# A change to a kernel

A Trainium2 kernel in Tile for eight cores. Each change is traced through the code before it is run; then its result is given, and at the end why.

## The inputs

From the reference program:

~~~python
D_MODEL = 1024
BATCH = 1
SEQ = 256
DEPTH = 2
HEAD_DIM = 64
N_GROUPS = 4
GROUP_WIDTH = D_MODEL // N_GROUPS
GROUP_HEADS = GROUP_WIDTH // HEAD_DIM
MIX_WIDTH = N_GROUPS * GROUP_WIDTH
IN_COLS = 9 * GROUP_WIDTH
MOBA_BLOCK = 256
MOBA_TOPK = 3
MOBA_QCHUNK = 16
DILATED_CFGS = ((128, 1), (512, 4), (2048, 16))
BAND = 128
CONV_WIDTH = 31
FFN_CONV_WIDTH = 3
D_FF = 2816
N_MEM = 256
ROPE_THETA = 10000.0
EPS = 1e-6
ATTN_SCALE = HEAD_DIM ** -0.5
kernel_name = 'hybrid_moba_dilated_conformer_block'
_drawn_inputs = setup_float32
def setup_float32(seed: int = 0) -> dict:
    key = jax.random.key(0)
    ks = jax.random.split(key, 24)
    f32 = jnp.float32
    def nrm(k, shape, scale):
        return jax.random.normal(k, shape, f32) * scale
    def gain(k, shape):
        return 1.0 + 0.02 * jax.random.normal(k, shape, f32)
    return {
        'x': nrm(ks[0], (BATCH, SEQ, D_MODEL), 1.0),
        'mem': nrm(ks[1], (BATCH, N_MEM, D_MODEL), 1.0),
        'norm_mix': gain(ks[2], (DEPTH, D_MODEL)),
        'w_in': nrm(ks[3], (DEPTH, D_MODEL, IN_COLS), D_MODEL ** -0.5),
        'q_norm_a': gain(ks[4], (DEPTH, HEAD_DIM)),
        'k_norm_a': gain(ks[5], (DEPTH, HEAD_DIM)),
        'q_norm_b': gain(ks[6], (DEPTH, HEAD_DIM)),
        'k_norm_b': gain(ks[7], (DEPTH, HEAD_DIM)),
        'q_norm_m': gain(ks[8], (DEPTH, HEAD_DIM)),
        'k_norm_m': gain(ks[9], (DEPTH, HEAD_DIM)),
        'mem_norm': gain(ks[10], (DEPTH, D_MODEL)),
        'w_mem_kv': nrm(ks[11], (DEPTH, D_MODEL, 2 * GROUP_WIDTH), D_MODEL ** -0.5),
        'conv_w': nrm(ks[12], (DEPTH, CONV_WIDTH, GROUP_WIDTH), CONV_WIDTH ** -0.5),
        'conv_b': nrm(ks[13], (DEPTH, GROUP_WIDTH), 0.02),
        'conv_ln_g': gain(ks[14], (DEPTH, GROUP_WIDTH)),
        'conv_ln_b': nrm(ks[15], (DEPTH, GROUP_WIDTH), 0.02),
        'w_conv_out': nrm(ks[16], (DEPTH, GROUP_WIDTH, GROUP_WIDTH), GROUP_WIDTH ** -0.5),
        'out_norm': gain(ks[17], (DEPTH, MIX_WIDTH)),
        'w_out': nrm(ks[18], (DEPTH, MIX_WIDTH, D_MODEL), MIX_WIDTH ** -0.5),
        'norm_ffn': gain(ks[19], (DEPTH, D_MODEL)),
        'w_up': nrm(ks[20], (DEPTH, D_MODEL, 2 * D_FF), D_MODEL ** -0.5),
        'ffn_conv_w': nrm(ks[21], (DEPTH, FFN_CONV_WIDTH, 2 * D_FF), FFN_CONV_WIDTH ** -0.5),
        'ffn_conv_b': nrm(ks[22], (DEPTH, 2 * D_FF), 0.02),
        'w_down': nrm(ks[23], (DEPTH, D_FF, D_MODEL), D_FF ** -0.5),
    }
def setup_float32(seed=0):
    import zlib
    import numpy as np
    out = dict(_drawn_inputs(seed))
    spreads = {}
    factors = {'q_norm_a': 7.508,
     'k_norm_a': 6.61,
     'q_norm_b': 7.186,
     'k_norm_b': 6.813,
     'q_norm_m': 5.41,
     'k_norm_m': 5.119,
     'mem_norm': 3.676,
     'conv_ln_g': 4.91,
     'conv_ln_b': 5.162,
     'out_norm': 2.747,
     'norm_ffn': 3.852,
     'ffn_conv_b': 3.697}
    for name, (base, spread) in spreads.items():
        noise = np.random.default_rng([zlib.crc32(name.encode()), seed]).standard_normal(out[name].shape)
        drawn = base * np.exp(spread * noise) if base else spread * noise
        out[name] = __import__('jax').numpy.asarray(drawn.astype(out[name].dtype))
    for name, factor in factors.items():
        out[name] = (out[name] * factor).astype(out[name].dtype)
    return out
def setup_inputs():
    return {k: jnp.asarray(v).astype(jnp.bfloat16) for k, v in setup_float32(0).items()}
~~~

## The kernel

This version passes the check below. Parts that the changes do not touch are left out, as marked.

~~~python
import numpy as np
import ml_dtypes
from concourse import mybir
import concourse.bass as bass
AF = mybir.ActivationFunctionType
ALU = mybir.AluOpType
AX = mybir.AxisListType
ET = mybir.EngineType
f32 = mybir.dt.float32
f16 = mybir.dt.float16
bf = mybir.dt.bfloat16
GROUPS = [list(range(8))]
EPS = 1e-6
NEG = -1e30
LNEXP = "natural_log_exp_and_others"
SILU = "silu_and_others"
GAINS = ("q_norm_a", "k_norm_a", "q_norm_b", "k_norm_b", "q_norm_m", "k_norm_m")
CLAMP = -43.0
DIAG = (22, 31)
def input_shard_spec():
    return {"mem": (None, ("core_a", "core_b", "hbm"), None)}
def _tables():
# ... lines 23 to 33 left out
    for c in (moba, dil):
        b = np.where(c > 0, np.log(np.maximum(c, 1.0)), NEG).astype(np.float32)
        bias.append(np.concatenate([b[0:128, 0:128], b[128:256, :]], 1))
    pick = np.zeros((2, 6, 4, 128), np.float32)
    for c in range(2):
        pick[c, 2 * c, 0] = 0.125
        pick[c, 2 * c + 1, 1] = 1.0
        pick[c, 4, 2] = 0.125
        pick[c, 5, 3] = 1.0
    return np.ascontiguousarray(cs), np.stack(bias), pick.astype(ml_dtypes.bfloat16)
def kernel(tc, ins, outs):
    nc = tc.nc
    V, S, P, T, D = nc.vector, nc.scalar, nc.gpsimd, nc.tensor, nc.sync
    cs_np, bias_np, pick_np = _tables()
    cs_d = nc.inline_tensor(cs_np, name="rope_cs")
    bias_d = nc.inline_tensor(bias_np, name="att_bias")
    pick_d = nc.inline_tensor(pick_np, name="gain_pick")
    id_np = np.concatenate([np.eye(128), -np.full((128, 128), 2.0 ** -8), np.eye(128) - 2.0 ** -8], 1)
    mask_np = np.zeros((128, 40), np.float32)
    for p in range(128):
        mask_np[p, [p // 32, 4 + p // 32, 8 + p % 32]] = 1.0
    mask_d = nc.inline_tensor(mask_np, name="row_masks")
    idb_d = nc.inline_tensor(np.eye(128).astype(ml_dtypes.bfloat16), name="ident_b")
    idh_d = nc.inline_tensor(id_np.astype(np.float16), name="ident_h")
    gate = [None]
    def dma(out, in_, eng=None):
        i = (eng or D).dma_start(out=out, in_=in_)
        for g in gate[0] or ():
            tc.add_manual_dep(i.ins, g.ins.name, mybir.DependencyInfo(mybir.DependencyClass.Sync, mybir.DependencyReason.DATA), reason="order")
        return i
    pid = nc.partition_id()
    selfcol = pid * 64 + (pid // 4) * 512
    memcol = (pid % 4) * 64
    with tc.sbuf_pool(name="sb", bufs=1) as sb, tc.psum_pool(name="pp", bufs=1) as pp, \
            tc.manual_schedule(engines={ET.PE, ET.DVE, ET.Activation, ET.Pool}):
        cnt = [0]
        def ps(bank, shape, dt=f32):
            cnt[0] += 1
            n = int(np.prod(shape[1:]))
            t = pp.tile([128, 512 if dt == f32 else 1024], dt, name=f"bank{bank}_{cnt[0]}", tag=f"bank{bank}")
# ... lines 74 to 79 left out
        def st(shape, dt, name):
            cnt[0] += 1
            return sb.tile(shape, dt, name=f"{name}_{cnt[0]}")
        def sc(shape, dt, name, bufs=1):
            cnt[0] += 1
            return sb.tile(shape, dt, name=f"{name}_{cnt[0]}", tag=name, bufs=bufs)
        def bank_group():
            first = []
            def mm(out, lhsT, rhs, stop=False):
                i = T.matmul(out, lhsT, rhs, start=not first, stop=stop, skip_group_check=True)
                first.append(i)
                return i
            return mm
        def bc_mid(ap, k):
            return ap.unsqueeze(1).to_broadcast([ap.shape[0], k, ap.shape[1]])
        def bc_in(ap, n):
            return ap.unsqueeze(2).to_broadcast([ap.shape[0], ap.shape[1], n])
        act = S.activation
        xm = st([64, 1024], bf, "xm")
        xs = st([128, 2, 1024], bf, "xs")
        idb = st([128, 128], bf, "idb")
        hcon = st([128, 3, 128], f16, "hcon")
        idh, cen0, cen1 = hcon[:, 0, :], hcon[:, 1, :], hcon[:, 2, :]
        cvm = st([16, 2, 128], bf, "cvm")
        cv = st([24, 2, 128], bf, "cv")
        cw = st([62, 2, 128], bf, "cw")
        gr = st([6, 2, 64], bf, "gr")
        pick = st([6, 4, 128], bf, "pick")
        csT = st([128, 2, 2, 64], f32, "csT")
        bias = st([128, 384], f32, "bias")
        masks = st([128, 40], f32, "masks")
        own8, own32 = masks[:, 0:8], masks[:, 8:40]
        fr = st([8, 2, 352], bf, "fr")
        w4 = [st([128, 8, 256], bf, "w4")] * 2
        wkv = [st([128, 8, 128], bf, "wkv")] * 2
        wcv = [st([128, 8, 512], bf, "wcv")] * 2
        wco = [st([128, 2, 256], bf, "wco")] * 2
        wo = [st([128, 8, 1024], bf, f"wo{l}") for l in range(2)]
        woc = [st([128, 2, 1024], bf, "woc")] * 2
        wup = [st([128, 8, 704], bf, f"wup{l}") for l in range(2)]
        wdn = [st([128, 3, 1024], bf, f"wdn{l}") for l in range(2)]
        def load_self(l, parts=1, engs=(None, None)):
            n = 8 // parts
            for h in range(parts):
                for j in range(4):
                    src = (selfcol, selfcol + 256, memcol + 2048, selfcol + 512)[j]
                    dma(w4[l][:, n * h : n * h + n, 64 * j : 64 * j + 64],
                        ins["w_in"][l][128 * n * h : 128 * n * (h + 1), bass.ds(src, 64)].rearrange("(k p) c -> p k c", p=128), engs[h])
        def load_kv(l, js=range(2)):
            for j in js:
                dma(wkv[l][:, :, 64 * j : 64 * j + 64],
                    ins["w_mem_kv"][l][:, bass.ds(memcol + 256 * j, 64)].rearrange("(k p) c -> p k c", p=128))
        def load_conv(l, js=range(3)):
            for j in js:
                if j == 2:
                    dma(wco[l][:], ins["w_conv_out"][l].rearrange("(k p) c -> p k c", p=128))
                    continue
                dma(wcv[l][:, 4 * j : 4 * j + 4, :],
                    ins["w_in"][l][512 * j : 512 * j + 512, 1536:2048].rearrange("(k p) c -> p k c", p=128))
        def load_out_conv(l):
            dma(woc[l][:], ins["w_out"][l][512:768, :].rearrange("(k p) c -> p k c", p=128))
        def load_out(l, part):
            w = ins["w_out"][l]
            if part < 2:
                dma(wo[l][0:64, 4 * part : 4 * part + 4, :], w[256 * part : 256 * part + 256, :].rearrange("(k p) c -> p k c", p=64))
            else:
                dma(wo[l][64:128, 0:4, :], w[768:1024, :].rearrange("(k p) c -> p k c", p=64))
        def load_up(l, j):
            dma(wup[l][:, :, 352 * j : 352 * j + 352],
                ins["w_up"][l][:, bass.ds(pid * 352 + 2816 * j, 352)].rearrange("(k p) c -> p k c", p=128))
        def load_fr():
            for gv in range(2):
                c = bass.ds(pid * 352 + 2816 * gv, 352)
                dma(fr[3 * gv : 3 * gv + 3, :, :], ins["ffn_conv_w"][:, :, c].rearrange("l j c -> j l c"))
                dma(fr[6 + gv : 7 + gv, :, :], ins["ffn_conv_b"][:, c].rearrange("(o l) c -> o l c", o=1))
        def load_down(l):
            dma(wdn[l][:, 0:2, :], ins["w_down"][l][bass.ds(pid * 352, 256), :].rearrange("(k p) c -> p k c", p=128))
            dma(wdn[l][0:96, 2, :], ins["w_down"][l][bass.ds(pid * 352 + 256, 96), :])
        dma(idb[:], idb_d[:], S)
        dma(cvm[0:8, :, :], ins["norm_mix"].rearrange("l (r p) -> r l p", p=128), S)
        dma(cvm[8:16, :, :], ins["mem_norm"].rearrange("l (r p) -> r l p", p=128), S)
        dma(cw[:], ins["conv_w"].rearrange("l j (t p) -> (j t) l p", p=128), S)
        dma(xs[:, 0, :], ins["x"][0][0:128, :])
        dma(xs[:, 1, :], ins["x"][0][128:256, :])
        dma(xm[32:64, :], ins["mem"][0])
        on = ins["out_norm"]
        S.preload_act_table_set(LNEXP)
        load_self(0, 2, (None, S))
        dma(csT[:], cs_d[:])
        load_kv(0)
        dma(hcon[:], idh_d[:].rearrange("p (a b) -> p a b", a=3))
        dma(bias[:], bias_d[bass.ds(pid // 4, 1), :, :].rearrange("a p c -> (a p) c"))
        def later_loads():
            load_conv(0, (0, 1))
            dma(cv[18:20, :, :], ins["conv_b"].rearrange("l (r p) -> r l p", p=128))
            load_out(0, 1)
            dma(cv[20:22, :, :], ins["conv_ln_g"].rearrange("l (r p) -> r l p", p=128))
            dma(cv[22:24, :, :], ins["conv_ln_b"].rearrange("l (r p) -> r l p", p=128))
            dma(cv[16:18, :, :], on[:, 512:768].rearrange("l (r p) -> r l p", p=128))
            load_out(0, 0)
            dma(cv[8:16, :, 0:64], on[:, 0:512].rearrange("l (r p) -> r l p", p=64))
            dma(cv[8:12, :, 64:128], on[:, 768:1024].rearrange("l (r p) -> r l p", p=64))
            dma(cv[12:16, :, 64:128], on[:, 768:1024].rearrange("l (r p) -> r l p", p=64))
            dma(cv[0:8, :, :], ins["norm_ffn"].rearrange("l (r p) -> r l p", p=128))
            load_out(0, 2)
            load_conv(0, (2,))
            load_out_conv(0)
            dma(xm[0:32, :], ins["x"][0][bass.ds(pid * 32, 32), :])
            dma(masks[:], mask_d[:])
        ones = st([128, 128], bf, "ones")
        P.memset(ones[:], 2.0 ** -10)
        eps = st([128, 2], f32, "eps")
        P.memset(eps[:, 0:1], EPS)
        P.memset(eps[:, 1:2], EPS / 256)
        eps1, eps256 = eps[:, 0:1], eps[:, 1:2]
        dma(pick[:], pick_d[bass.ds(pid // 4, 1)].rearrange("o a b c -> (o a) b c"), P)
        for j, nm in enumerate(GAINS):
            dma(gr[j : j + 1, :, :], ins[nm].rearrange("(o l) d -> o l d", o=1), P)
        onesh = st([128, 128], f16, "onesh")
        P.memset(onesh[:], 1.0)
        ones18 = st([128, 128], bf, "ones18")
        P.memset(ones18[:], 2.0 ** -18)
        on256 = st([128, 128], bf, "on256")
        P.memset(on256[:], 2.0 ** -8)
        d1 = st([128, 128], bf, "d1")
        P.memset(d1[:], 0.0)
        P.memset(d1[0:64, 0:64], 2.0 ** -8)
        P.memset(d1[64:128, 64:128], 2.0 ** -8)
        NP = 4
        KP = 8 // NP
        hts = {"m": [st([128, KP, 288], f16, f"htm{h}") for h in range(NP)], "f": [st([128, KP, 256], f16, f"htf{h}") for h in range(NP)]}
        for h in range(NP):
            P.memset(hts["m"][h][:, :, 0:32], 0.0)
        msm = st([128, 9, 34], f32, "msm")
        msf = st([128, 256], f32, "msf")
        P.memset(msm[:, 0, :], 1.0)
        ub = [st([128, 258], f16, f"ub{i}") for i in range(6)]
        for i in range(6):
            P.memset(ub[i][:, 0:2], 0.0)
        snd = st([128, 8, 32], f16, "snd")
        P.memset(snd[64:128, :, :], 0.0)
        def hview(key, i):
            t = hts[key][i]
            return t[:, :, 32:288] if key == "m" else t[:]
        def hk(key, k):
            return hview(key, k // KP)[:, k % KP, :]
        def warm(bank, n):
            p = ps(bank, [128, 4, 128])
            for _ in range(n):
                T.matmul(p, ones[:], bc_mid(ones[:], 4), start=True, stop=True)
        def rstd(out, src, bias_ap, scale=1.0):
            act(out, src, AF.Ln, bias=bias_ap, scale=scale)
            act(out, out, AF.Exp, scale=-0.5)
        warm(5, 5)
        ssx = st([128, 2], f32, "ssx")
        junk = sc([128, 8, 4, 32], bf, "part10")
        junk = junk[:].rearrange("p a b c -> p (a b c)")
        junk2 = sc([128, 8, 4, 32], bf, "part11")
        junk2 = junk2[:].rearrange("p a b c -> p (a b c)")
        xmT_p = ps(6, [128, 8, 64], bf)
        xps = [ps(h, [128, 4, 256], bf) for h in range(2)]
        mhT = st([128, 8, 256], f16, "mhT")
        xT = st([128, 8, 32], f32, "xT")
        idf = st([128, 128], f32, "idf")
        mh = [st([128, 8, 32], f16, f"mh{l}") for l in range(2)]
        def gather_mem(l):
            with tc.collective(replica_groups=GROUPS, shared_outs=[mhT[:]], sems=1) as cc:
                inc = cc.remote_dma_broadcast_einops(
                    mhT[:].rearrange("p k (R f) -> p k R f", R=8), mh[l][:], remote_sem=cc.sems[0], repeat="R p k f -> S p k R f")
                cc.wait_inc(cc.sems[0], inc, acquire=[mhT[:]])
        mcol0 = st([128, 2, 2], f32, "mcol0")
        def start_own():
            p = ps(3, [128, 8, 32], bf)
            for k in range(8):
                T.transpose(p[:, k, :], xm[0:32, 128 * k : 128 * k + 128], idb[0:32, 0:32])
            S.copy(xT[:], p)
            P.tensor_copy(idf[:], idb[:])
            P.tensor_tensor(mh[1][:], mr[:], bc_in(gmem[:, 1, :], 32), ALU.mult)
        def start_ms():
            V.tensor_scalar(mcol0[:, 1, :], ssx[:], 2.0 ** -18, None, ALU.mult)
            rstd(mcol0[:, 0, :], mcol0[:, 1, :], eps256)
        def start_msb():
            p = ps(4, [128, 256])
            for t in range(2):
                ids = st([128, 128], f16, f"ids{t}")
                V.tensor_scalar(ids[:], idb[:], mcol0[:, 0, t : t + 1], None, ALU.mult)
                T.matmul(p[:, 128 * t : 128 * t + 128], onesh[:], ids[:], start=True, stop=True)
            return p
        def end_msb(p):
            S.copy(msm[:, 1:9, 0:32], p.rearrange("p (a b) -> p a b", a=8))
        tabA = [st([128, 2, 3, 64], f16, f"tabA{l}") for l in range(2)]
# ... lines 271 to 274 left out
        def start_tabs():
            G = ps(7, [128, 4, 2, 64])
            for j in range(4):
                T.matmul(G[:, j, :, :], pick[:, j, :], gr[:], start=True, stop=True)
            def copies():
                S.copy(Gs[:], G)
                for l in range(2):
                    V.tensor_tensor(tabA[l][:, :, 2, :], bc_mid(Gs[:, 2, l, :], 2), bc_mid(Gs[:, 3, l, :], 2), ALU.mult)
            def tabs(l, G, ts=range(2)):
                eng = V if l == 0 else P
                sw = bass.AP(G.tensor, G.offset + 64 * l + 32, [list(G.ap[0]), [128, 2], [-32, 2], [1, 32]])
                for t in ts:
                    eng.tensor_tensor(tabA[l][:, t, 0:2, :], G[:, 0:2, l, :], bc_mid(csT[:, t, 0, :], 2), ALU.mult)
                    cs1 = csT[:, t, 1, :].rearrange("p (h d) -> p h d", h=2)
                    cs1 = cs1.unsqueeze(1).to_broadcast([128, 2, 2, 32])
                    eng.tensor_tensor(tabB[l][:, t, :, :].rearrange("p b (h d) -> p b h d", h=2), sw, cs1, ALU.mult)
            tabs_of.append(lambda l, ts=range(2): tabs(l, Gs[:], ts))
            copies()
        def start_cw():
            p = ps(4, [128, 2, 62], bf)
            for l in range(2):
                T.transpose(p[:, l, :], cw[:, l, :], idb[0:62, 0:62])
            V.tensor_copy(cvT[:, :, 24:86], p)
        def start_cv():
            p = ps(5, [128, 2, 24], bf)
            for l in range(2):
                T.transpose(p[:, l, :], cv[:, l, :], idb[0:24, 0:24])
            V.tensor_copy(cvT[:, :, 8:24], p[:, :, 8:24])
            V.tensor_scalar(cvT[:, :, 0:8], p[:, :, 0:8], 1.0 / 16, None, ALU.mult)
# ... lines 304 to 312 left out
        def conv_diag(l, a, b, eng):
            eng.tensor_tensor(dgc[l][:, a:b, :], bc_mid(idb[:], b - a), bc_in(cvT[:, l, 24 + a : 24 + b], 128), ALU.mult)
        made = [0, 0]
        def diags(l, n):
            for _ in range(n):
                a, b = made[l], min(made[l] + 4, 2 * DIAG[l])
                if a < b:
                    conv_diag(l, a, b, P)
                made[l] = b
        def diags_v(l, n):
            for _ in range(n):
                a, b = made[l], min(made[l] + 4, 2 * DIAG[l])
                for j in range(a, b):
                    V.tensor_scalar(dgc[l][:, j, :], idb[:], cvT[:, l, 24 + j : 25 + j], None, ALU.mult)
                made[l] = b
# ... lines 328 to 339 left out
        for k in range(8):
            T.transpose(xmT_p[:, k, 32:64], xm[32:64, 128 * k : 128 * k + 128], idb[32:64, 32:64])
        sq0 = st([128, 8, 32], bf, "sq0")
        def x_out(k):
            V.tensor_scalar(hk("m", 2 * k), xps[0][:, k, :], gmix[:, 0, 2 * k : 2 * k + 1], None, ALU.mult)
            act(hk("m", 2 * k + 1), xps[1][:, k, :], AF.Copy, scale=gmix[:, 0, 2 * k + 1 : 2 * k + 2])
# ... lines 346 to 348 left out
        V.tensor_tensor(sq0[:], raw[:], raw[:], ALU.mult)
        warm(5, 2)
        mp0 = ps(5, [128, 32])
        for k in range(8):
            T.matmul(mp0, ones[:], sq0[:, k, :], start=(k == 0), stop=(k == 7))
        warm(3, 3)
        rm = st([128, 32], f32, "rm")
        mr = sc([128, 8, 32], f32, "rog")
# ... lines 357 to 365 left out
        later_loads()
        tabs_of = []
        start_tabs()
        start_ms()
        tabs_of[0](0)
        C_FFN, C_ON, C_ONC, C_CB, C_LG, C_LB, C_CW = 0, 8, 16, 18, 20, 22, 24
        kmT = [st([64, 256], f16, f"kmT{l}") for l in range(2)]
# ... lines 373 to 375 left out
            def proj_k():
                o["kt"] = ps(b0, [64, 2, 256])
                for k in range(8):
                    T.matmul(o["kt"][:, 0, :], wkv[l][:, k, 0:64], mhT[:, k, :], start=(k == 0), stop=(k == 7))
            def proj_v():
                o["vp"] = ps(b1, [128, 2, 64])
                for t in range(2):
                    for k in range(8):
                        T.matmul(o["vp"][:, t, :], mhT[:, k, 128 * t : 128 * t + 128], wkv[l][:, k, 64:128], start=(k == 0), stop=(k == 7))
            def stats():
                sq = sc([64, 256], bf, "ksq")
                act(sq[:], o["kt"][:, 0, :], AF.Square)
                T.matmul(o["kt"][:, 1, :], ones[0:64, 0:64], sq[:], start=True, stop=True)
                o["rs"] = sc([64, 256], f32, "krs")
                rstd(o["rs"][:], o["kt"][:, 1, :], eps1[0:64], 16.0)
            def copied():
                vmm[l] = sc([128, 2, 64], f16, "vm")
                S.copy(vmm[l][:], o["vp"])
            def scaled():
                V.tensor_tensor(kmT[l][:], o["kt"][:, 0, :], o["rs"][:], ALU.mult)
            return proj_k, proj_v, stats, copied, scaled
        def mix(l, x, extra=()):
# ... lines 398 to 400 left out
            def a_proj0():
                o["pq"] = [ps(2 + t, [128, 256]) for t in range(2)]
                for k in range(6):
                    for t in range(2):
                        T.matmul(o["pq"][t], hk("m", k)[:, 128 * t : 128 * t + 128], w4[l][:, k, :], start=(k == 0), stop=False)
            def a_proj1():
                for t in range(2):
                    for k in range(6, 8):
                        T.matmul(o["pq"][t], hk("m", k)[:, 128 * t : 128 * t + 128], w4[l][:, k, :], start=False, stop=(k == 7))
            def a_ms():
# ... lines 411 to 414 left out
                else:
                    mc = sc([128, 2, 8], f32, "amc")
                    V.tensor_tensor(mc[:], msm[:, 1:9, 32:34].rearrange("p r a -> p a r"), bc_mid(own8, 2), ALU.mult)
                    mv = sc([128, 2, 2], f32, "amv")
                    V.tensor_reduce(mv[:], mc[:].rearrange("p a (t q) -> p a t q", t=2), AX.X, ALU.add)
                    V.tensor_scalar(o["e"][:], mv[:, 1, :], EPS / 256, EPS, ALU.add, ALU.mult)
                    o["rv"] = mv[:, 0, :]
            def a_ev(t):
                qf = o["qf", t] = sc([128, 4, 64], f16, f"qf{t}")
                S.copy(qf[:].rearrange("p a b -> p (a b)"), o["pq"][t])
                sq = o["sq", t] = sc([128, 3, 64], f32, f"asq{t}")
                act(sq[:], qf[:, 0:3, :], AF.Square)
            def a_rope(t):
# ... lines 428 to 431 left out
                pa = qf[:, 0:2, :]
                swapped = bass.AP(pa.tensor, pa.offset + 32, [list(pa.ap[0]), [64, 2], [-32, 2], [1, 32]])
                V.tensor_tensor(t2[:].rearrange("p b (h d) -> p b h d", h=2), swapped,
                                tabB[l][:, t, :, :].rearrange("p b (h d) -> p b h d", h=2), ALU.mult)
            def a_red(t):
                ss = o["ss", t] = sc([128, 3], f32, f"ass{t}")
                V.tensor_reduce(ss[:], o["sq", t][:], AX.X, ALU.add)
                rstd(ss[:], ss[:], o["e"][:, t : t + 1], 1.0 / 64)
                V.tensor_tensor(o["t1", t][:, 0:2, :], o["t1", t][:, 0:2, :], o["t2", t][:], ALU.add)
            def a_qn(t):
                qn = o["qn", t] = sc([128, 3, 64], f16, f"qn{t}")
                V.tensor_tensor(qn[:], o["t1", t][:], bc_in(o["ss", t][:], 64), ALU.mult)
                o["tp", t] = ps(t, [64, 2, 128], f16)
                for j in range(2):
                    T.transpose(o["tp", t][:, j, :], qn[:, j, :], idh)
                if t == 0:
                    o["tm"] = ps(7, [64, 2, 128], f16)
                T.transpose(o["tm"][:, t, :], qn[:, 2, :], idh)
            def a_v():
                v = o["v"] = sc([128, 2, 64], f16, "v")
                for t in range(2):
                    if l == 0:
                        act(v[:, t, :], o["qf", t][:, 3, :], AF.Copy, scale=o["rv"][:, t : t + 1])
                    else:
                        P.tensor_scalar(v[:, t, :], o["qf", t][:, 3, :], o["rv"][:, t : t + 1], None, ALU.mult)
            def a_qkT(t):
                if t == 0:
                    o["qkT"] = sc([64, 2, 2, 128], f16, "qkT")
                    V.tensor_copy(o["qkT"][:, 0, :, :], o["tp", t])
                else:
                    V.tensor_copy(o["qkT"][:, 1, :, :], o["tp", t])
                    o["qmT"] = sc([64, 1, 128], f16, "qmT")
                    S.copy(o["qmT"][:], o["tm"][:, bass.ds(pid // 4, 1), :])
            def a_s0():
                for n, s in (("lg", [128, 384]), ("nm", [128, 3]), ("sm", [128, 3]), ("ars", [128, 3])):
                    o[n] = sc(s, f32, n)
                o["pr"] = sc([128, 640], f16, "pr")
                o["pT"] = sc([128, 5, 128], f16, "pT")
                o["lp", 0] = ps(2, [128, 128])
                T.matmul(o["lp", 0], o["qkT"][:, 0, 0, :], o["qkT"][:, 0, 1, :], start=True, stop=True)
            def a_s1():
                o["lp", 1] = ps(3, [128, 256])
                T.matmul(o["lp", 1].rearrange("p (a b) -> p a b", a=2), o["qkT"][:, 1, 0, :], o["qkT"][:, :, 1, :], start=True, stop=True)
            def a_s2():
                o["lp", 2] = ps(6, [128, 256])
                T.matmul(o["lp", 2], o["qmT"][:, 0, :], kmT[l][:], start=True, stop=True)
            RNG = ((0, 128), (128, 384), (384, 640))
            def a_max(i):
                a, b = RNG[i]
                lp = o["lp", i]
                if i < 2:
                    V.tensor_tensor_reduce(out=o["lg"][:, a:b], in0=lp, in1=bias[:, a:b], scale=-1.0, scalar=1e38,
                                           op0=ALU.add, op1=ALU.min, accum_out=o["nm"][:, i : i + 1])
                    act(o["pr"][:, a:b], o["lg"][:, a:b], AF.Exp, bias=o["nm"][:, i : i + 1], scale=-1.0, accum_out=o["sm"][:, i : i + 1])
                else:
                    V.tensor_reduce(o["nm"][:, 2:3], lp, AX.X, ALU.max, negate=True)
                    act(o["pr"][:, a:b], lp, AF.Exp, bias=o["nm"][:, 2:3], accum_out=o["sm"][:, 2:3])
            def a_pn(i):
                a, b = RNG[i]
                V.reciprocal(o["ars"][:, i : i + 1], o["sm"][:, i : i + 1])
                V.tensor_scalar(o["pr"][:, a:b], o["pr"][:, a:b], o["ars"][:, i : i + 1], None, ALU.mult)
                n = (b - a) // 128
                o["pt", i] = ps((0, 1, 7)[i], [128, n, 128], f16)
                for j in range(n):
                    T.transpose(o["pt", i][:, j, :], o["pr"][:, a + 128 * j : a + 128 * j + 128], idh)
            def a_pT(i):
                a, b = (0, 1, 3)[i], (1, 3, 5)[i]
                if i == 1:
                    V.tensor_copy(o["pT"][:, a:b, :], o["pt", i])
                else:
                    S.copy(o["pT"][:, a:b, :], o["pt", i])
            def a_pv(i):
                v, pT = o["v"], o["pT"]
                if i == 0:
                    o["po"] = ps(2, [64, 256])
                    T.matmul(o["po"][:, 0:128], v[:, 0, :], pT[:, 0, :], start=True, stop=True)
                elif i == 1:
                    T.matmul(o["po"][:, 128:256], v[:, 0, :], pT[:, 1, :], start=True, stop=False)
                    T.matmul(o["po"][:, 128:256], v[:, 1, :], pT[:, 2, :], start=False, stop=True)
                    gate[0] = [V.tensor_copy(snd[0:64, :, :].rearrange("p a b -> p (a b)"), o["po"])]
                else:
                    pm = ps(6, [128, 128])
                    for j in range(2):
                        T.matmul(pm[64:128, :], vmm[l][:, j, :], pT[:, 3 + j, :], start=(j == 0), stop=(j == 1), tile_position=(0, 64))
                    gate[0].append(S.copy(snd[64:128, bass.ds((pid // 4) * 4, 4), :], pm[64:128, :].rearrange("p (a b) -> p a b", a=4)))
            def a_send():
                rcv = o["rcv"] = sc([128, 8, 32], f16, "rcv")
                with tc.collective(replica_groups=GROUPS, shared_outs=[rcv[:]], sems=1) as cc:
                    inc = cc.remote_dma_broadcast_einops(rcv[:], snd[:], remote_sem=cc.sems[0], rearrange="R p S f -> S p R f")
                    cc.wait_inc(cc.sems[0], inc, acquire=[rcv[:]])
            def c_win(i):
                if i == 0:
                    o["win"] = sc([128, 8, 64], f16, "win")
                    o["rw"] = sc([128, 64], f16, "rw")
                    (V if l == 0 else P).tensor_copy(o["rw"][:].rearrange("p (a b) -> p a b", a=2), msm[:, bass.ds(pid, 2), 0:32])
                for q in range(i * NP // 2, (i + 1) * NP // 2):
                    (V if l == 0 or q >= 2 else P).tensor_tensor(o["win"][:, KP * q : KP * q + KP, :], hts["m"][q][:, :, bass.ds(pid * 32, 64)], bc_mid(o["rw"][:], KP), ALU.mult)
            def c_proj(i):
                if i == 0:
                    o["cp"] = ps(4, [128, 4, 64])
                    o["cmm"] = bank_group()
                for k in range(4 * i, 4 * i + 4):
                    for c in range(4):
                        o["cmm"](o["cp"][:, c, :], wcv[l][:, k, 128 * c : 128 * c + 128], o["win"][:, k, :], stop=(k == 7))
            def c_gate():
                g = o["g"] = sc([128, 2, 64], f32, "cg")
                V.tensor_scalar(g[:], o["cp"][:, 2:4, :], CLAMP, None, ALU.max)
            def sigmoid(g):
                act(g, g, AF.Exp, scale=-1.0)
                act(g, g, AF.Ln, bias=1.0)
                act(g, g, AF.Exp, scale=-1.0)
            def c_sig(i):
                g = o["g"][:]
                if i == 0:
                    act(g, g, AF.Exp, scale=-1.0)
                elif i == 1:
                    act(g, g, AF.Ln, bias=1.0)
                else:
                    act(g, g, AF.Exp, scale=-1.0)
            def c_u():
                u = o["u"] = sc([128, 2, 64], f16, "cu")
                V.tensor_tensor(u[:], o["cp"][:, 0:2, :], o["g"][:], ALU.mult)
                o["cz"] = ps(5, [128, 512])
                o["czmm"] = bank_group()
            def c_prod():
                j0, j1 = DIAG[l], 31
                o["prod"] = sc([128, 2 * (j1 - j0), 32], f16, "prod")
                ua = o["u"][:]
                src = bass.AP(ua.tensor, ua.offset + 2 + j0, [list(ua.ap[0]), [1, j1 - j0], [64, 2], [1, 32]])
                V.tensor_tensor(
                    o["prod"][:].rearrange("p (j t) r -> p j t r", t=2),
# ... lines 563 to 565 left out
                )
            def c_diag(j0, j1):
                for j in range(j0, j1):
                    for t in range(2):
                        o["czmm"](z(32 * t, 1), dgc[l][:, 2 * j + t, :], o["u"][:, t, 2 + j : 34 + j], stop=(j == 30))
            def c_sum():
                for j in range(31 - DIAG[l]):
                    o["czmm"](o["cz"][:, 0:64], idh, o["prod"][:, 2 * j : 2 * j + 2, :], stop=(j == 30 - DIAG[l]))
            def z(a, n):
                r = o["cz"][:, a : a + 32 * n]
                return r.rearrange("p (t r) -> p t r", t=n) if n > 1 else r
            def c_y0():
                y = sc([128, 2, 32], f16, "cy")
                V.tensor_tensor(y[:], z(0, 2), bc_in(cvT[:, l, C_CB : C_CB + 2], 32), ALU.add)
                for a in range(2):
                    for b in range(2):
                        T.matmul(z(64, 2)[:, a, :], cen1 if a == b else cen0, y[:, b, :], start=(b == 0), stop=(b == 1))
# ... lines 583 to 592 left out
            def c_ln():
                y = o["y2"] = sc([128, 2, 32], f32, "cy2")
                V.tensor_tensor(y[:], o["yg"][:], bc_mid(o["cr"][:], 2), ALU.mult)
                V.tensor_tensor(y[:], y[:], bc_in(cvT[:, l, C_LB : C_LB + 2], 32), ALU.add)
                e = o["e2"] = sc([128, 2, 32], f32, "ce2")
                V.tensor_scalar(e[:], y[:], CLAMP, None, ALU.max)
                sigmoid(e[:])
            def c_out():
                s = sc([128, 2, 32], f16, "cs")
                V.tensor_tensor(s[:], o["y2"][:], o["e2"][:], ALU.mult)
                for c in range(2):
                    for k in range(2):
                        T.matmul(z(160, 2)[:, c, :], wco[l][:, k, 128 * c : 128 * c + 128], s[:, k, :], start=(k == 0), stop=(k == 1))
            def c_cog():
                og = o["cog"] = sc([128, 2, 32], f16, "cog")
                V.tensor_tensor(og[:], z(160, 2), bc_in(cvT[:, l, C_ONC : C_ONC + 2], 32), ALU.mult)
                osq = o["cosq"] = sc([128, 2, 32], bf, "cosq")
                act(osq[:], z(160, 2), AF.Square)
            def c_gp():
                gp = ps(1, [128, 32])
                for t in range(2):
                    T.matmul(gp, on256[:], o["cosq"][:, t, :], start=(t == 0), stop=(t == 1))
                o["cr2"] = sc([128, 32], f32, "crs2")
                rstd(o["cr2"][:], gp, eps1)
            def c_mm():
                cn = sc([128, 2, 32], f16, "cn")
                V.tensor_tensor(cn[:], o["cog"][:], bc_mid(o["cr2"][:], 2), ALU.mult)
                for h in range(2):
                    for c in range(2):
                        for d in range(4):
                            e = 4 * h + d
                            o["wmm"][h](o["wp"][h][:, d, :], woc[l][:, c, 128 * e : 128 * e + 128], cn[:, c, :], stop=(c == 1))
            def p_sq():
                rcv = o["rcv"]
                dyn = bass.ds((pid // 4) * 4, 4)
                sq = sc([128, 8, 32], bf, "rsq")
                V.tensor_tensor(sq[0:64, :, :], rcv[0:64, :, :], rcv[0:64, :, :], ALU.mult)
                V.tensor_tensor(sq[64:128, 0:4, :], rcv[64:128, dyn, :], rcv[64:128, dyn, :], ALU.mult)
                gp = ps(7, [128, 2, 32])
                for r in range(4, 8):
                    T.matmul(gp[:, 1, :], d1[0:64, :], sq[0:64, r, :], start=(r == 4), stop=(r == 7))
                for r in range(4):
                    T.matmul(gp[:, 0, :], d1[:], sq[:, r, :], start=(r == 0), stop=(r == 3))
                og = o["og"] = sc([128, 8, 32], f32, "rog")
                P.tensor_tensor(og[0:64, :, :], rcv[0:64, :, :], bc_in(cvT[0:64, l, C_ON : C_ON + 8], 32), ALU.mult)
                P.tensor_tensor(og[64:128, 0:4, :], rcv[64:128, dyn, :], bc_in(cvT[64:128, l, C_ON : C_ON + 4], 32), ALU.mult)
                o["rs"] = sc([128, 2, 32], f32, "ors")
                rstd(o["rs"][:], gp, eps1)
            def p_mx():
                rs, og = o["rs"], o["og"]
                mx = o["mx"] = sc([128, 8, 32], f16, "mx")
                V.tensor_tensor(mx[:, 0:4, :], og[:, 0:4, :], bc_mid(rs[:, 0, :], 4), ALU.mult)
                V.tensor_tensor(mx[0:64, 4:8, :], og[0:64, 4:8, :], bc_mid(rs[0:64, 1, :], 4), ALU.mult)
            def p_mm():
                o["wp"] = [ps(b, [128, 4, 32]) for b in (3, 4)]
                o["wmm"] = [bank_group() for _ in range(2)]
            def p_half(h):
                    mx = o["mx"]
                    for r in (4, 5, 6, 7, 0, 1, 2, 3):
                        n = 128 if r < 4 else 64
                        for d in range(4):
                            e = 4 * h + d
                            o["wmm"][h](o["wp"][h][:, d, :], wo[l][0:n, r, 128 * e : 128 * e + 128], mx[0:n, r, :])
            both = [
                (0.0, a_proj0), (0.73, a_proj1), (1.35, lambda: a_ev(0)), (1.4, a_ms),
                (1.8, lambda: a_ev(1)), (1.9, lambda: a_rope(0)), (2.2, lambda: a_red(0)),
                (2.4, lambda: a_rope(1)), (2.45, lambda: a_red(1)), (2.5, lambda: a_qn(0)), (2.61, lambda: a_qkT(0)), (2.62, a_s0),
                (2.7, lambda: a_qn(1)), (2.8, lambda: a_max(0)), (2.9, lambda: a_qkT(1)), (3.8, a_s1),
            ]
            early = [
                (1.38, lambda: warm(5, 3)), (3.82, lambda: c_win(0)), (3.83, lambda: c_win(1)),
                (3.95, lambda: c_proj(0)), (4.0, lambda: a_max(1)), (4.01, a_v),
                (4.07, lambda: a_pn(0)), (4.075, a_s2), (4.08, lambda: c_proj(1)), (4.12, lambda: a_pT(0)), (4.13, c_gate), (4.14, lambda: c_sig(0)),
                (4.3, lambda: a_max(2)), (4.32, lambda: c_sig(1)), (4.33, lambda: a_pn(1)),
                (4.4, lambda: a_pT(1)), (4.42, lambda: c_sig(2)), (4.5, lambda: a_pv(0)), (4.56, c_u), (4.57, lambda: a_pn(2)), (4.6, lambda: a_pv(1)),
                (4.61, lambda: c_diag(0, 10)),
                (4.75, lambda: a_pT(2)), (4.8, lambda: a_pv(2)), (4.85, a_send),
                (4.86, lambda: c_diag(10, 17)), (4.861, c_prod),
                (4.9, lambda: c_diag(17, DIAG[0])), (4.95, c_sum), (5.0, c_y0), (5.1, c_y1), (5.4, c_ln), (5.5, p_sq), (5.75, c_out), (5.8, c_cog), (5.85, p_mx), (7.05, c_gp), (7.1, p_mm), (7.2, lambda: p_half(0)), (7.3, lambda: p_half(1)), (7.5, c_mm),
            ]
            late = [
                (1.45, lambda: c_win(0)), (1.46, lambda: c_win(1)), (1.5, lambda: c_proj(0)), (1.7, lambda: c_proj(1)), (1.95, a_v),
                (2.55, c_gate), (2.56, lambda: c_sig(0)), (2.57, lambda: c_sig(1)), (2.58, lambda: c_sig(2)),
                (3.2, c_u), (3.85, a_s2), (3.9, lambda: a_pn(0)), (3.92, lambda: c_diag(0, 10)), (3.95, lambda: a_pT(0)), (4.0, lambda: a_max(1)), (4.1, lambda: a_max(2)),
                (4.2, lambda: c_diag(10, 20)), (4.4, lambda: a_pn(1)), (4.42, lambda: a_pv(0)), (4.43, lambda: c_diag(20, 31)),
                (4.5, lambda: a_pn(2)), (4.51, c_y0), (4.55, lambda: a_pT(1)), (4.6, lambda: a_pT(2)), (4.7, lambda: a_pv(1)), (4.8, lambda: a_pv(2)),
                (4.85, a_send), (4.9, c_y1), (5.0, c_ln), (6.0, p_sq),
                (6.5, c_out), (6.6, c_cog), (6.61, p_mx), (6.65, c_gp), (6.8, p_mm), (6.9, lambda: p_half(0)), (7.0, lambda: p_half(1)), (7.3, c_mm),
            ]
            for t, f in both + (early if l == 0 else late):
                add(t, f)
            for _, _, f in sorted(steps, key=lambda s: (s[0], s[1])):
                f()
            return o["wp"], x
        def all_gather(key, h, mo):
            ms = msm if key == "m" else msf
            dst = [hview(key, i).rearrange("p k (R f) -> p k R f", R=8) for i in range(NP)]
            outs_ = [t[:] for t in hts[key]] + [ms[:]]
            with tc.collective(replica_groups=GROUPS, shared_outs=outs_, sems=NP + 1) as cc:
                inc = []
                for i in range(NP):
                    inc.append(cc.remote_dma_broadcast_einops(dst[i], h[i][:], remote_sem=cc.sems[i], repeat="R p k f -> S p k R f"))
                if key == "m":
                    inc.append(cc.remote_dma_broadcast_einops(msm[:, 1:9, :], mo[:], remote_sem=cc.sems[NP], repeat="R p f -> S p R f"))
                else:
                    dm = msf[:].rearrange("p (R f) -> p R f", R=8)
                    inc.append(cc.remote_dma_broadcast_einops(dm, mo[:, 0:32], remote_sem=cc.sems[NP], repeat="R p f -> S p R f"))
                for i in range(NP + 1):
                    cc.wait_inc(cc.sems[i], inc[i], acquire=[outs_[i]])
        def residual(x, delta, g, key):
            xn = sc([128, 8, 32], f32, "xn", 2)
            sq = sc([128, 8, 32], bf, "nsq")
            h = [sc([128, KP, 32], f16, "h", 2 * NP) for _ in range(NP)]
            for i in range(2):
                a = slice(4 * i, 4 * i + 4)
                V.tensor_tensor(xn[:, a, :], x[:, a, :], delta[i], ALU.add)
                for q in range(i * NP // 2, (i + 1) * NP // 2):
                    b = slice(KP * q, KP * q + KP)
                    V.tensor_tensor(h[q][:], xn[:, b, :], bc_in(g[:, b], 32), ALU.mult)
            act(sq[:], xn[:], AF.Square)
            warm(5, 3)
            p = ps(6, [128, 32])
            for k in range(8):
                T.matmul(p, ones18[:], sq[:, k, :], start=(k == 0), stop=(k == 7))
            mo = sc([128, 34], f32, "mo", 2)
            act(mo[:, 0:32], p, AF.Ln, bias=eps256)
            gate[0] = [act(mo[:, 0:32], mo[:, 0:32], AF.Exp, scale=-0.5)]
            if key == "m":
                jk = sc([128, 2, 32], f32, "jk")
                for a, src in ((1, p), (0, mo[:, 0:32])):
                    gate[0].append(V.tensor_tensor_reduce(out=jk[:, a, :], in0=src, in1=own32, scale=1.0, scalar=0.0,
                                                          op0=ALU.mult, op1=ALU.add, accum_out=mo[:, 32 + a : 33 + a]))
            all_gather(key, h, mo)
            warm(5, 1)
            return xn[:]
        def prep_diag(l, t):
            w = min(128, 352 - 128 * t)
            src = fT[0:w, l, t, 0:6].unsqueeze(2).to_broadcast([w, 6, w])
            P.tensor_tensor(dg[l][0:w, :, 0:w], bc_mid(idb[0:w, 0:w], 6), src, ALU.mult)
            src = fT[:, l, 1, 3:6].unsqueeze(2).to_broadcast([128, 3, 128])
            P.tensor_tensor(dv[l][:], bc_mid(idb[:], 3), src, ALU.mult)
        def ffn(l, in_wait):
            W = [min(128, 352 - 128 * t) for t in range(3)]
# ... lines 736 to 744 left out
            def evac(i):
                w = W[i // 2]
                V.tensor_tensor(ub[i][0:w, 2:258], ups[i][0:w, :], msf[0:w, :], ALU.mult)
# ... lines 748 to 757 left out
            def gate_val(t):
                    i, w = 2 * t + 1, W[t]
                    hs[t] = sc([128, 256], bf, f"fh{t}")
                    V.scalar_tensor_tensor(hs[t][0:w, :], cps[i][0:w, :], fT[0:w, l, t, 7:8], hs["a", t][0:w, :], ALU.add, ALU.mult)
# ... lines 762 to 775 left out
            def glu(t):
                hs[t] = sc([128, 256], bf, f"fh{t}")
                V.tensor_tensor(hs[t][0 : W[t], :], hs["y", 2 * t + 1][0 : W[t], :], hs["a", t][0 : W[t], :], ALU.mult)
# ... lines 779 to 787 left out
            def whole(i):
                for q in range(NP):
                    up(i, q)
# ... lines 791 to 805 left out
            acc = [ps(4 + b, [128, 2, 256]) for b in range(4)]
            mms = [bank_group() for _ in range(4)]
            def down(t, b):
                w = W[t]
                for kk in range(2):
                    d0 = 128 * (2 * b + kk)
                    mms[b](acc[b][:, kk, :], wdn[l][0:w, t, d0 : d0 + 128], hs[t][0:w, :], stop=(t == 2))
            conv(3)
            conv(4)
            conv(5)
            S.preload_act_table_set(LNEXP)
            gate_val(1)
            gate_val(2)
            n = 2 if l == 1 else 4
            part = [sc([128, 8, 8 // n, 32], bf, f"part{l}{i}") for i in range(n)]
            rcv = [sc([128, 8, 8 // n, 32], bf, f"prc{l}{i}") for i in range(n)]
            for b in range(4):
                down(0, b)
            for h in range(2):
                for t in (1, 2):
                    for b in (2 * h, 2 * h + 1):
                        down(t, b)
                for b in (2 * h, 2 * h + 1):
                    if l == 1:
                        dst = part[h][:, :, slice(b % 2, b % 2 + 3, 2), :]
                    else:
                        dst = part[b][:]
                    dst = dst.rearrange("p s k r -> p k s r")
                    src = acc[b].rearrange("p k (s r) -> p k s r", s=8)
                    if b % 2 == 0:
                        V.tensor_copy(dst, src)
                    else:
                        gate[0] = [S.copy(dst, src)]
            with tc.collective(replica_groups=GROUPS, shared_outs=[t[:] for t in rcv], sems=n) as cc:
                inc = []
                for i in range(n):
                    inc.append(cc.remote_dma_broadcast_einops(rcv[i][:], part[i][:], remote_sem=cc.sems[i], rearrange="R p S k f -> S p R k f"))
                for i in range(n):
                    cc.wait_inc(cc.sems[i], inc[i], acquire=[rcv[i][:]])
            in_wait()
            return rcv
        def summed(rcv):
            out = []
            for i in range(2):
                p = ps(i, [128, 4, 32])
                mm = bank_group()
                for b in range(2):
                    for r in range(8):
                        mm(p[:, 2 * b : 2 * b + 2, :], idb[:], rcv[2 * i + b][:, r, :, :], stop=(r == 7))
                out.append(p)
            return out
        msb = []
        mk, mv, mt, mc, ms_ = mem_steps(0, 6, 5)
        dg = [None, None]
        dv = [None, None]
        def diag(l):
            dg[l] = st([128, 6, 128], bf, f"dg{l}")
            dv[l] = st([128, 3, 128], bf, f"dv{l}")
            prep_diag(l, 2)
        extra = [
            (0.55, 22, lambda: diags(0, 12)),
            (1.95, 0, lambda: msb.append(start_msb())),
            (2.95, 2, lambda: end_msb(msb[0])),
            (2.75, 4, mk),
            (3.805, 5, mv),
            (3.81, 6, mt),
            (3.9, 7, mc),
            (4.05, 8, ms_),
            (4.58, 9, start_cv),
            (4.86, 10, lambda: load_up(0, 0)),
            (4.87, 11, lambda: load_up(0, 1)),
            (5.2, 12, start_own),
            (4.51, 13, lambda: tabs_of[0](1)),
            (4.88, 18, lambda: load_down(0)),
            (4.865, 19, load_fr),
            (4.87, 13, lambda: diags(1, 2)),
            (7.8, 15, lambda: diags(1, 4)),
        ]
        wp, x = mix(0, xT[:], extra)
        x = residual(x, wp, cvT[:, 0, C_FFN : C_FFN + 8], "f")
        gate[0] = [start_fr()]
        gather_mem(1)
        load_self(1)
        diag(0)
        diags(1, 14 - made[1] // 4)
        load_kv(1)
        load_conv(1, (0,))
        mk, mv, mt, mc, ms_ = mem_steps(1, 2, 6)
        def mem_in_wait():
            mk()
            mt()
            mv()
            ms_()
            mc()
        rcv = ffn(0, mem_in_wait)
        load_conv(1, (1, 2))
        x = residual(x, summed(rcv), gmix[:, 1, :], "m")
        load_out_conv(1)
        diags_v(1, 2)
        load_out(1, 0)
        load_out(1, 1)
        load_out(1, 2)
        load_up(1, 0)
        wp, x = mix(1, x, [(5.2, 3, lambda: diag(1)), (4.86, 0, lambda: load_up(1, 1)), (4.87, 1, lambda: load_down(1))])
        x = residual(x, wp, cvT[:, 1, C_FFN : C_FFN + 8], "f")
        xr = st([128, 2, 128], f32, "xr")
        def turn_x():
            for i in range(2):
                p = ps(2 + i, [128, 2, 128])
                for b in range(2):
                    for q in range(2):
                        c = 64 * i + 32 * q
                        T.matmul(p[c : c + 32, b, :], x[:, 4 * i + 2 * q + b, :], idf[:], start=True, stop=True, tile_position=(0, c))
                V.tensor_copy(xr[64 * i : 64 * i + 64, :, :], p[64 * i : 64 * i + 64, :, :])
        rcv = ffn(1, turn_x)
        full = [xs[64 * i : 64 * i + 64, :, :].rearrange("p a (b c) -> p (a b) c", c=256) for i in range(2)]
        xo = st([128, 2, 128], bf, "xo")
        for i in range(2):
            p = ps(i, [128, 2, 128])
            h = slice(64 * i, 64 * i + 64)
            for r in range(8):
                for b in range(2):
                    T.matmul(p[h, b, :], rcv[i][:, r, 2 * b : 2 * b + 2, :], idb[:], start=(r == 0 and b == 0), stop=(r == 7),
                             skip_group_check=True, tile_position=(0, 64 * i))
            V.tensor_tensor(xo[h, :, :], p[h, :, :], xr[h, :, :], ALU.add)
        with tc.collective(replica_groups=GROUPS, shared_outs=full, sems=2) as cc:
            inc = []
            for i in range(2):
                inc.append(cc.remote_dma_broadcast_einops(full[i], xo[64 * i : 64 * i + 64, :, :].rearrange("p a b -> p (a b)"), remote_sem=cc.sems[i], repeat="R p f -> S p R f"))
            for i in range(2):
                cc.wait_inc(cc.sems[i], inc[i], acquire=[full[i]])
        o = outs[0][0].rearrange("(R r) (q c) -> q r R c", r=32, q=4)
        for q in range(4):
            (D if q % 2 == 0 else S).dma_start(out=o[q], in_=full[q // 2][32 * (q % 2) : 32 * (q % 2) + 32, :, :])
~~~

## The check

Each version is built for the chip and then run in the instruction-level simulator with its race detector on. The run must end, and the outputs must be finite and agree with the reference within bounds. A version can fail by a data race, a semaphore race, a deadlock, NaN or inf, wrong values, a read of memory that it has not written, or a refusal by the build. The simulator fills memory that was never written with NaN and refuses most reads of bytes that still belong to an earlier tile. Tile gives a tile its slot at its first write; tiles of one tag take their slots in the order in which the code first writes them, while other ready work may be reordered; a deadlock over slots is found when the kernel is built. The race detector takes semaphore waits and drains, with what follows from them, as order. Queue order serves between TensorE's matmuls and transposes, except in the row-tile case below; on another engine it does not order a compute instruction's write after an earlier compute instruction's read, whatever the distance. It also counts as data races, when nothing orders them, two engines on one PSUM bank and 32-partition quadrant, reads included; two matmuls from different row tiles of one tiling mode into one bank and quadrant; and two Pool instructions in which different Q7 cores both read or both write the same 16 partitions, the cores being counted from each operand's start partition. A wait on an engine's compute instruction covers its earlier compute instructions. Most reads of SBUF or PSUM bytes last written under another tensor's name are refused, padding included.

## Change 1, to the kernel above

~~~diff
--- before.py
+++ after.py
@@ -170,10 +170,12 @@
         dma(hcon[:], idh_d[:].rearrange("p (a b) -> p a b", a=3))
         dma(bias[:], bias_d[bass.ds(pid // 4, 1), :, :].rearrange("a p c -> (a p) c"))
         def later_loads():
+            dma(masks[:], mask_d[:])
+            dma(xm[0:32, :], ins["x"][0][bass.ds(pid * 32, 32), :])
+            dma(cv[18:20, :, :], ins["conv_b"].rearrange("l (r p) -> r l p", p=128))
+            dma(cv[20:22, :, :], ins["conv_ln_g"].rearrange("l (r p) -> r l p", p=128))
             load_conv(0, (0, 1))
-            dma(cv[18:20, :, :], ins["conv_b"].rearrange("l (r p) -> r l p", p=128))
             load_out(0, 1)
-            dma(cv[20:22, :, :], ins["conv_ln_g"].rearrange("l (r p) -> r l p", p=128))
             dma(cv[22:24, :, :], ins["conv_ln_b"].rearrange("l (r p) -> r l p", p=128))
             dma(cv[16:18, :, :], on[:, 512:768].rearrange("l (r p) -> r l p", p=128))
             load_out(0, 0)
@@ -184,17 +186,15 @@
             load_out(0, 2)
             load_conv(0, (2,))
             load_out_conv(0)
-            dma(xm[0:32, :], ins["x"][0][bass.ds(pid * 32, 32), :])
-            dma(masks[:], mask_d[:])
         ones = st([128, 128], bf, "ones")
         P.memset(ones[:], 2.0 ** -10)
         eps = st([128, 2], f32, "eps")
         P.memset(eps[:, 0:1], EPS)
         P.memset(eps[:, 1:2], EPS / 256)
         eps1, eps256 = eps[:, 0:1], eps[:, 1:2]
-        dma(pick[:], pick_d[bass.ds(pid // 4, 1)].rearrange("o a b c -> (o a) b c"), P)
         for j, nm in enumerate(GAINS):
             dma(gr[j : j + 1, :, :], ins[nm].rearrange("(o l) d -> o l d", o=1), P)
+        dma(pick[:], pick_d[bass.ds(pid // 4, 1)].rearrange("o a b c -> (o a) b c"), P)
         onesh = st([128, 128], f16, "onesh")
         P.memset(onesh[:], 1.0)
         ones18 = st([128, 128], bf, "ones18")
@@ -660,13 +660,13 @@
                 (2.7, lambda: a_qn(1)), (2.8, lambda: a_max(0)), (2.9, lambda: a_qkT(1)), (3.8, a_s1),
             ]
             early = [
-                (1.38, lambda: warm(5, 3)), (3.82, lambda: c_win(0)), (3.83, lambda: c_win(1)),
+                (1.38, lambda: warm(5, 3)), (2.82, lambda: c_win(0)), (2.83, lambda: c_win(1)),
                 (3.95, lambda: c_proj(0)), (4.0, lambda: a_max(1)), (4.01, a_v),
-                (4.07, lambda: a_pn(0)), (4.075, a_s2), (4.08, lambda: c_proj(1)), (4.12, lambda: a_pT(0)), (4.13, c_gate), (4.14, lambda: c_sig(0)),
-                (4.3, lambda: a_max(2)), (4.32, lambda: c_sig(1)), (4.33, lambda: a_pn(1)),
-                (4.4, lambda: a_pT(1)), (4.42, lambda: c_sig(2)), (4.5, lambda: a_pv(0)), (4.56, c_u), (4.57, lambda: a_pn(2)), (4.6, lambda: a_pv(1)),
-                (4.61, lambda: c_diag(0, 10)),
-                (4.75, lambda: a_pT(2)), (4.8, lambda: a_pv(2)), (4.85, a_send),
+                (4.02, lambda: a_pn(0)), (4.075, a_s2), (4.08, lambda: c_proj(1)), (4.1, lambda: a_pn(1)), (4.12, lambda: a_pT(0)),
+                (4.2, lambda: a_max(2)), (4.3, c_gate), (4.31, lambda: c_sig(0)), (4.32, lambda: c_sig(1)),
+                (4.4, lambda: a_pT(1)), (4.41, lambda: a_pv(0)), (4.42, lambda: c_sig(2)), (4.5, lambda: a_pn(2)), (4.56, c_u),
+                (4.6, lambda: a_pv(1)), (4.61, lambda: c_diag(0, 10)), (4.7, lambda: a_pT(2)),
+                (4.75, lambda: a_pv(2)), (4.8, a_send),
                 (4.86, lambda: c_diag(10, 17)), (4.861, c_prod),
                 (4.9, lambda: c_diag(17, DIAG[0])), (4.95, c_sum), (5.0, c_y0), (5.1, c_y1), (5.4, c_ln), (5.5, p_sq), (5.75, c_out), (5.8, c_cog), (5.85, p_mx), (7.05, c_gp), (7.1, p_mm), (7.2, lambda: p_half(0)), (7.3, lambda: p_half(1)), (7.5, c_mm),
             ]
@@ -865,17 +865,17 @@
         extra = [
             (0.55, 22, lambda: diags(0, 12)),
             (1.95, 0, lambda: msb.append(start_msb())),
-            (2.95, 2, lambda: end_msb(msb[0])),
-            (2.75, 4, mk),
-            (3.805, 5, mv),
-            (3.81, 6, mt),
+            (2.56, 2, lambda: end_msb(msb[0])),
+            (2.55, 4, mk),
+            (3.78, 5, mv),
+            (3.79, 6, mt),
             (3.9, 7, mc),
             (4.05, 8, ms_),
-            (4.58, 9, start_cv),
+            (4.43, 9, start_cv),
             (4.86, 10, lambda: load_up(0, 0)),
             (4.87, 11, lambda: load_up(0, 1)),
             (5.2, 12, start_own),
-            (4.51, 13, lambda: tabs_of[0](1)),
+            (4.865, 12, lambda: tabs_of[0](1)),
             (4.88, 18, lambda: load_down(0)),
             (4.865, 19, load_fr),
             (4.87, 13, lambda: diags(1, 2)),
~~~

### Trace

1. The hunks in order.
   - `later_loads`: `masks`, `xm[0:32]`, `cv[18:20]` and `cv[20:22]` are issued first. No DMA is added or dropped.
   - Pool queue: the `pick` DMA moves behind the six `gr` DMAs.
   - `early`: `c_win` 3.82/3.83 to 2.82/2.83 (`msm`, `hts["m"]`, `rw`, `win`); `a_pn(0)` to 4.02, `a_pn(1)` to 4.1, `a_max(2)` to 4.2, `c_gate` to 4.3, `c_sig(0)` to 4.31, `a_pv(0)` to 4.41, `a_pn(2)` to 4.5, `a_pT(2)` to 4.7, `a_pv(2)` to 4.75, `a_send` to 4.8 (banks 0, 1, 2, 4, 6, 7, `snd`, `gate[0]`).
   - `extra`: `end_msb` to 2.56 (bank 4, `msm`), `mk` to 2.55 (bank 6), `mv` to 3.78 (bank 5), `mt` to 3.79, `start_cv` to 4.43 (bank 5, `cvT`), `tabs_of[0](1)` to 4.865 (Pool, `tabA[1]`, `tabB[1]`).

2. The loads. Does any reader come before its DMA in code? `xm[0:32]` is read in `start_own` at 5.2. The transposes into `xmT_p` before `later_loads()` read `xm[32:64]`, loaded separately. `masks` is used through `own8` and `own32`, in `residual` and in `a_ms` of layer 1. The transposes in `start_cv` read all 24 rows of `cv`: rows 0–7, 8–15, 16–17, 18–19, 20–21 and 22–23 are still loaded, with rows 8–15 filled in halves 0:64 and 64:128. `later_loads()` is called before `mix`, so every write precedes the read at 4.43, and Tile supplies the waits.

3. The `pick` DMA. `start_tabs` reads `pick` and `gr` in `T.matmul(G[:, j, :, :], pick[:, j, :], gr[:], ...)`, called after both. Only issue order changes; closed.

4. `c_win` early: does it read `msm` before it is written? It reads `msm[:, bass.ds(pid, 2), 0:32]`. For core 0 that is slots 0 and 1, for core 4 slots 4 and 5, for core 7 slots 7 and 8. Slot 0 is `P.memset(msm[:, 0, :], 1.0)`; slots 1–8 come from `S.copy(msm[:, 1:9, 0:32], ...)` in `end_msb`. That now sits at 2.56, before 2.82. Had only `c_win` moved, 2.82 would have preceded the old 2.95; the paired move closes it.

5. The other operand of `c_win`: `hts["m"][q][:, :, bass.ds(pid * 32, 64)]`. Core 0 takes columns 0–63 (32 zeroed by Pool, 32 from data); core 7 takes 224–287, the end of width 288. The data are written through `hk("m", k)` before `mix`; the call of `x_out` lies partly in left-out lines, but `a_proj0` at 0.0 already reads the same data. All operands are in SBUF, on V. `win` and `rw` are first used by layer 0 here and next read by `c_proj(0)` at 3.95.

6. Bank 4. `start_msb` writes at 1.95, `end_msb` reads at 2.56, `c_proj(0)` first writes `cp` at 3.95. `c_gate` at 4.3 follows `c_proj(1)` at 4.08, and `c_u` at 4.56 is the last reader of `cp`. The next bank 4 tile is `wp`, at 7.2. The order is sound.

7. Bank 6. `mk` writes `kt[:, 0]` at 2.55; `mt` at 3.79 squares it, writes `kt[:, 1]` and reads that back; `ms_` at 4.05 reads both parts; `a_s2` at 4.075 writes `lp2`; `a_max(2)` at 4.2 reads it; `a_pv(2)` at 4.75 writes `pm`. Each tile's last reader precedes the next tile's first write. The start flag of `kt[:, 1]` clears bits, not data, per the Trainium skill's PSUM page, and `kt[:, 0]` is complete by then.
   Can `mk` stall PE in a cycle? It waits for `mhT`, whose first gather lies in left-out lines. Its old place was also ahead of `a_s1` and `c_proj`, and no printed sender of `mh[0]` comes from the steps it now overtakes (`a_qn(1)`, `a_s0`). No printed line forms a cycle.

8. Bank 5, the likeliest trap. `warm` runs at 1.38, `mv` writes `vp` at 3.78, `mc` reads at 3.9, `start_cv` writes at 4.43 and V reads in the same step. `c_u` at 4.56 calls `ps(5, ...)` for `cz`, but its first write is `c_diag(0, 10)` at 4.61. The chain is `vp`, `cv` transpose, `cz`, with all readers finished in code order. Formerly `start_cv` lay between the call for `cz` and its first write; now it lies before both.

9. Attention order.
   - `a_pn(0)` at 4.02 needs `sm[:, 0]` from 2.8; bank 0's `tp0` was read at 2.61.
   - `a_pn(1)` at 4.1 needs `a_max(1)` at 4.0; bank 1's `tp1` was read at 2.9.
   - `a_pT(0)` at 4.12, `a_pT(1)` at 4.4.
   - `a_pv(0)` at 4.41 needs `pT[:, 0]`, `v` from 4.01 and bank 2, whose `lp0` was read at 2.8.
   - `a_pn(2)` at 4.5 needs `sm[:, 2]` from 4.2; bank 7's `tm` was read in `a_qkT(1)` at 2.9.
   - `a_pv(1)` at 4.6 needs `pT[:, 1:3]` from 4.4.
   - `a_pT(2)` at 4.7, then `a_pv(2)` at 4.75 with `vmm[0]` from 3.9.

   `c_sig` runs 4.31, 4.32, 4.42, before `c_u` at 4.56.

10. `gate[0]` is set in `a_pv(1)` at 4.6, extended in `a_pv(2)` at 4.75. Both halves of `snd` are written before `a_send` at 4.8. The gated loads are at 4.86 and later; no `dma` falls between.

11. `tabs_of[0](1)` at 4.865. With key 12 it sorts before `load_fr`, key 19; the sort key omits the function, so a tie could not raise an error. It reads `Gs` and `csT`, never reallocated in the printed lines, and writes tables for `mix(1)`. Are Pool's cores crossed? Its operands start at partition 0 and span 128, so core k keeps partitions 16k to 16k+15. The Pool instruction of `p_sq` starting at partition 64 counts its cores from there, whatever tensors it touches, but it follows these at 5.5 in the old order as in the new. Pool work after the send already existed in `diags(1, 2)` at 4.87.

12. Shared tags: `mr` uses "rog", read by `start_own` at 5.2, before `og` is first written at 5.5. Neither time moved. No tile is enlarged, so space is unchanged.

13. Weighing. No fault was found in the printed lines. The riskiest new access is the `msm` read of `c_win` at 2.82, closed by `(2.56, 2, lambda: end_msb(msb[0]))`; next is bank 5, closed by `mc` at 3.9 and the first write of `cz` at 4.61. The residual risk is the left-out text of `mem_steps` and `a_ms`. The forecast is that the version passes.

Verdict before the run: it passes the check (chance of passing: 90 in 100).

### Result

The version passed the check.

## Why change 1 passed

A near version deadlocked:

~~~text
concourse.bass_interp.DeadlockException: Deadlock detected!
Tile bank5_136_601 (needed by I-602, InstMatmult from kernel.py::301) is waiting for a slot of tag 'bank5' of pool 'pp' (bufs=1); all of that tag's slots are held by bank5_132_550.
If the tiles on a line above must be live at the same time, raise bufs= for their tag or give some of them another tag.
Core 0, ins I-603, InstMatmult from kernel.py::301 deadlocked waiting for instruction I-602, InstMatmult from kernel.py::301 to start in instruction I-603
Core 0, ins I-604, InstTensorCopy from kernel.py::302 deadlocked waiting for instruction I-602, InstMatmult from kernel.py::301 to complete in instruction I-604
[cut]
~~~

From that version to this one:

~~~diff
--- before.py
+++ after.py
@@ -872,5 +872,5 @@
             (3.9, 7, mc),
             (4.05, 8, ms_),
-            (4.862, 9, start_cv),
+            (4.43, 9, start_cv),
             (4.86, 10, lambda: load_up(0, 0)),
             (4.87, 11, lambda: load_up(0, 1)),
~~~

The tightest point is bank 5, whose tag has one slot (`bufs=1`). `c_u` at 4.56 calls `ps(5, [128, 512])` for `cz`, but the tile takes the slot only at its first write, `c_diag(0, 10)` at 4.61. From there `cz` stays live through `c_diag(17, DIAG[0])`, `c_sum`, `c_y0` and on to `c_cog`, which reads `z(160, 2)` at 5.8.

The passing version puts `start_cv` at 4.43. By then `vp` has been read by `mc` at 3.9, and `start_cv` both writes its tile and reads it on V before 4.61, so the slot is free for `cz`.

The near version put it at 4.862, between `c_diag(10, 17)` at 4.86 and `c_diag(17, DIAG[0])` at 4.9. Its message says `bank5_136_601`, needed by I-602, waits for a slot held by `bank5_132_550`. The number after `bank5_` is the tile counter. Counting back from 136, the `ps` call in `start_cv`, 135 is `prod`, 134 `rcv` and 133 `pm`, so 132 is `cz`. The remaining matmuls into `cz` stand behind I-602 in the written TensorE order, and `tc.manual_schedule` names `ET.PE`, so the slot cannot be released. I-603 waits behind I-602, and I-604, an InstTensorCopy, is likely the `cvT` copy.

The rule comes from the message, with the check's text that a slot is taken at first write.

The trace in hindsight. Step 8 decided it: it listed bank 5's tiles in first-write order and set `start_cv` before the 4.61 write. Step 6 is false in "The next bank 4 tile is `wp`, at 7.2": `p_mm` opens banks 3 and 4 as `wp[0]` and `wp[1]`, and bank 4's `wp[1]` is first written by `p_half(1)` at 7.3. The conclusion stands, since `c_u` at 4.56 is still earlier. Step 7 is false in "`ms_` at 4.05 reads both parts": `scaled` reads `kt[:, 0]` and the SBUF tile `rs`, and `kt[:, 1]` is last read by the `rstd` in `mt` at 3.79. The order on bank 6 still holds, since `a_s2` comes at 4.075. Step 5 is wrong in two details: `c_proj(0)` reads `win` but not `rw`, which is read only inside `c_win`, and `a_proj0` reads chunks 0 to 5 only, with `a_proj1` at 0.73 reading the other two. Both still come before 2.82, so nothing changes. Steps 5 and 7 left the first loading of `hts["m"]` and the first gather of `mhT` to left-out lines, and step 11 took the sort tie-break from the printed `sorted` call with `add` left out. The pass settles those doubts for this simulator run; no chip run is shown.

To carry over. When a step that borrows a single-slot PSUM bank is moved in a manually ordered schedule, check that it does not fall between the first write and the last use of another tile of that tag, counting from the first write and not from the `ps` call.
